# A change to a kernel

A Trainium2 kernel in raw Bass. Each change is traced through the code before it is run; then its result is given, and at the end why.

## The inputs

From the reference program:

~~~python
D_MODEL = 1024
BATCH = 1
SEQ = 1024
DEPTH = 2
GRID_W = 64
CTX_LEN = 256
RET_HEADS = 8
RET_DK = 64
RET_DV = 64
QK_WIDTH = RET_HEADS * RET_DK
RET_WIDTH = RET_HEADS * RET_DV
CONV_CH = 512
CONV_WIDTH = 31
MIX_WIDTH = RET_WIDTH + CONV_CH
D_FF = 4 * D_MODEL
CHUNK = 128
ROPE_BASE = 10000.0
LN_EPS = 1e-5
DEEPNORM_ALPHA = (2 * DEPTH) ** 0.25
DEEPNORM_BETA = (8 * DEPTH) ** -0.25
Q_OFF = 0
K_OFF = Q_OFF + QK_WIDTH
V_OFF = K_OFF + QK_WIDTH
G_OFF = V_OFF + RET_WIDTH
A_OFF = G_OFF + RET_WIDTH
B_OFF = A_OFF + CONV_CH
IN_WIDTH = B_OFF + CONV_CH
kernel_name = 'hybrid_retention_conformer_dit'
_drawn_inputs = setup_inputs
def setup_inputs(seed: int = 0) -> dict:
    key = jax.random.key(seed)
    ks = jax.random.split(key, 22)
    f32 = jnp.float32
    def nrm(k, shape, s):
        return jax.random.normal(k, shape, f32) * s
    base_rate = jnp.log(-jnp.log1p(-(2.0 ** (-5.0 - jnp.arange(RET_HEADS, dtype=f32)))))
    v_scale = jnp.ones((IN_WIDTH,), f32).at[V_OFF:G_OFF].set(DEEPNORM_BETA)
    return {
        'x': nrm(ks[0], (BATCH, SEQ, D_MODEL), 1.0),
        'c': nrm(ks[1], (BATCH, D_MODEL), 1.0),
        'ctx': nrm(ks[2], (BATCH, CTX_LEN, D_MODEL), 1.0),
        'c_ctx': nrm(ks[3], (D_MODEL,), 1.0),
        'w_ada': nrm(ks[4], (DEPTH, D_MODEL, 6 * D_MODEL), 0.5 * D_MODEL ** -0.5),
        'b_ada': nrm(ks[5], (DEPTH, 6 * D_MODEL), 0.01),
        'w_in': nrm(ks[6], (DEPTH, D_MODEL, IN_WIDTH), D_MODEL ** -0.5) * v_scale,
        'ret_log_rate_fwd': base_rate + nrm(ks[7], (DEPTH, RET_HEADS), 0.1),
        'ret_log_rate_bwd': base_rate + nrm(ks[8], (DEPTH, RET_HEADS), 0.1),
        'ret_gn_w': 1.0 + nrm(ks[9], (DEPTH, RET_WIDTH), 0.02),
        'ret_gn_b': nrm(ks[10], (DEPTH, RET_WIDTH), 0.02),
        'conv_w': nrm(ks[11], (DEPTH, CONV_WIDTH, CONV_CH), CONV_WIDTH ** -0.5),
        'conv_b': nrm(ks[12], (DEPTH, CONV_CH), 0.02),
        'conv_ln_w': 1.0 + nrm(ks[13], (DEPTH, CONV_CH), 0.02),
        'conv_ln_b': nrm(ks[14], (DEPTH, CONV_CH), 0.02),
        'w_out': nrm(ks[15], (DEPTH, MIX_WIDTH, D_MODEL), DEEPNORM_BETA * MIX_WIDTH ** -0.5),
        'ln1_w': 1.0 + nrm(ks[16], (DEPTH, D_MODEL), 0.02),
        'ln1_b': nrm(ks[17], (DEPTH, D_MODEL), 0.02),
        'w_ff1': nrm(ks[18], (DEPTH, D_MODEL, D_FF), D_MODEL ** -0.5),
        'w_ff2': nrm(ks[19], (DEPTH, D_FF, D_MODEL), DEEPNORM_BETA * D_FF ** -0.5),
        'ln2_w': 1.0 + nrm(ks[20], (DEPTH, D_MODEL), 0.02),
        'ln2_b': nrm(ks[21], (DEPTH, D_MODEL), 0.02),
    }
def setup_inputs(seed=0):
    import zlib
    import numpy as np
    out = dict(_drawn_inputs(seed))
    spreads = {}
    factors = {'b_ada': 6.312,
     'ret_log_rate_fwd': 22.648,
     'ret_log_rate_bwd': 22.712,
     'ret_gn_w': 41.925,
     'ret_gn_b': 41.938,
     'conv_b': 8.0,
     'conv_ln_w': 34.129,
     'conv_ln_b': 34.402}
    for name, (base, spread) in spreads.items():
        noise = np.random.default_rng([zlib.crc32(name.encode()), seed]).standard_normal(out[name].shape)
        drawn = base * np.exp(spread * noise) if base else spread * noise
        out[name] = jnp.asarray(drawn.astype(out[name].dtype))
    for name, factor in factors.items():
        out[name] = (out[name] * factor).astype(out[name].dtype)
    return out
~~~

## The kernel

This version passes the check below. Parts that the changes do not touch are left out, as marked.

~~~python
from contextlib import ExitStack
import numpy as np
import concourse.bass as bass
from concourse import mybir
from concourse.alu_op_type import AluOpType as ALU
F32 = mybir.dt.float32
F32R = mybir.dt.float32r
ACT = mybir.ActivationFunctionType
AX = mybir.AxisListType
P = 128
D = 1024
KT = D // P
DEPTH = 2
CTX_TILES, LAT_TILES = 2, 8
NT = CTX_TILES + LAT_TILES
NTOK = NT * P
HEADS, DK = 8, 64
PAIRS = HEADS // 2
CONV = 512
TAPS = 31
REACH = TAPS // 2
FF = 4 * D
IN_WIDTH = 6 * 512
GRID_W = 64
EPS = 1e-5
ALPHA = float((2 * DEPTH) ** 0.25)
K_SCALE = DK ** -0.5
UNIT = 1024
BLK = 256
NBLK = FF // BLK
RING = 6
IN_UNITS, OUT_UNITS = 24, 8
LAYER_UNITS = IN_UNITS + OUT_UNITS + 4 * NBLK
UT = REACH + CTX_TILES * P + 2 * REACH + LAT_TILES * P + REACH
def tiles_of(layer):
    return list(range(0 if layer < DEPTH - 1 else CTX_TILES, NT))
def chunks_of(layer):
    lat = [(CTX_TILES, 4), (CTX_TILES + 4, 4)]
    return ([(0, CTX_TILES)] if layer < DEPTH - 1 else []) + lat
GROUPS = [("AB", 0), ("AB", 1), ("Q", 0), ("AB", 2), ("Q", 1), ("AB", 3), ("Q", 2), ("Q", 3)]
UNIT_OF = {group: sum(2 if kind == "AB" else 4 for kind, _ in GROUPS[:i]) for i, group in enumerate(GROUPS)}
PROJ_BANKS = 3
ADA_FIRST = 2
ADA_OWN = list(range(ADA_FIRST, 6))
ADA_PIECES_FIRST = ADA_FIRST * KT
ADA_PIECES_OWN = len(ADA_OWN) * KT
def conv_chain(layer):
    lat = len(chunks_of(layer)) - 2
    return [(tap, r) for r in (*range(lat, lat + 2), *range(lat)) for tap in range(TAPS)]
# ... lines 50 to 58 left out
    def last_step(u):
        group = max((g for g in GROUPS if UNIT_OF[g] <= u), key=UNIT_OF.get)
        kind = group[0] if group[0] == "Q" else "BA"[u - UNIT_OF[group]]
        return max(n for n, st in enumerate(steps) if st[:2] == (kind, group[1]))
# ... lines 63 to 68 left out
    pieces = [(s, k) for s in (() if layer else ADA_OWN) for k in range(KT)]
# ... lines 70 to 160 left out
def layer_counts(l):
# ... lines 162 to 170 left out
           "cn_shift mix_hi mix_lo silu_g sq_done ln_var ln_pow ln_shift ln_act ln1_done ln2_var ln2_pow ln2_shift "
           "ln2_act ln2_done",
        n // 2: "ln_x ln_own ln2_x ln2_own",
    }
    counts = {name: k for k, names in each.items() for name in names.split()}
    counts.update(
        small_in=96 if l else 32, mod2_in=64, conv_in=80, rope_in=32, rows_in=96, gate_in=64, gate2_in=64, cv_st=64,
        tr_in=t_in + t_mlp, hi_in=t_in + t_mlp, mod_in=t_in + t_mlp, split_in=t_in + t_mlp, gn_aff=2 * n,
        proj_done=2 * conv_steps + q_tiles, post_evac=ret_steps,
        sig_done=conv_steps, glu_done=conv_steps, conv_op=4 * TAPS * runs, scan_op=2 * NT * PAIRS,
        rot_part=4 * q_tiles, rot_done=2 * q_tiles,
        z_done=2 * n, z_read=2 * n)
    for name in "qk_ready v_ready vdec_done u_done u_evac".split():
# ... lines 184 to 193 left out
def build(nc, x, c, ctx, c_ctx, w_ada, b_ada, w_in, rate_f, rate_b, gn_w, gn_b, conv_w, conv_b,
          cln_w, cln_b, w_out, ln1_w, ln1_b, w_ff1, w_ff2, ln2_w, ln2_b, const_cols, const_rope, out):
    es = ExitStack()
    with es:
        es.enter_context(nc.allow_non_contiguous_dma(reason="small per-channel columns"))
        def sb(name, shape, dt=F32):
            return es.enter_context(nc.sbuf_tensor(name, shape, dt))
        def sem(name):
            return es.enter_context(nc.semaphore(name))
        ada_d = nc.dram_tensor("ada_rows", (DEPTH, 2, 6 * D), F32, kind="Internal").ap()
        o_d = nc.dram_tensor("retention_rows", (DEPTH, NTOK, 512), F32, kind="Internal").ap()
        g_d = nc.dram_tensor("gate_rows", (DEPTH, NTOK, 512), F32, kind="Internal").ap()
        cv_d = nc.dram_tensor("conv_columns", (DEPTH, 4, P, NTOK), F32, kind="Internal").ap()
        x_d = nc.dram_tensor("residual_rows", (LAT_TILES * P, D), F32, kind="Internal").ap()
        X_WORDS, W_WORDS, H_WORDS, SLOTS = 2 * KT * NTOK, 4 * UNIT, 2 * NTOK, 2 * UNIT
        with nc.sbuf_tensor("plain_words", [P, X_WORDS + 2 * W_WORDS + 2 * H_WORDS], F32) as plain:
# ... lines 210 to 217 left out
        KEEP, Y_SIZE = 656, 6400
        WORK = KEEP + NT * D + Y_SIZE
        work = sb("work", [P, WORK])
        def carver(at, limit):
            state = [at]
            def take(*shape):
                n = int(np.prod(shape))
                piece = work[:, state[0]:state[0] + n]
                state[0] += n
                assert state[0] <= limit, (state[0], limit)
                if len(shape) == 2:
                    piece = piece.rearrange("p (a b) -> p a b", b=shape[1])
                elif len(shape) == 3:
                    piece = piece.rearrange("p (a b c) -> p a b c", b=shape[1], c=shape[2])
                return piece
            return take
# ... lines 234 to 252 left out
        XA = KEEP
        YA = XA + NT * D
        X = work[:, XA:YA].rearrange("p (t d) -> p t d", d=D)
# ... lines 256 to 284 left out
        sq = y(512)
        z_t = y(512)
        ln1_rows = work[:, YA:YA + 2 * D].rearrange("p (a b) -> p a b", b=D)
        y = carver(YA, WORK)
        gate2 = y(2, D)
        relu = y(2, 512)
        act32 = y(2, 512)
        y_t = y(2, 512)
        ln2_rows = work[:, YA + 2 * D:YA + 4 * D].rearrange("p (a b) -> p a b", b=D)
        ada_first = [plain[:, i * D:(i + 1) * D] for i in range(ADA_PIECES_FIRST)]
        H_AT = X_WORDS + 2 * W_WORDS
        ada_whole = work[:, WORK - 2 * P - D:WORK - 2 * P]
        ada_half = [plain[:, at + SLOTS:at + H_WORDS] for at in (H_AT, H_AT + H_WORDS)]
        ada_b = [work[:, WORK - 2 * P:WORK], plain[:, ADA_PIECES_FIRST * D:ADA_PIECES_FIRST * D + 2 * P]]
        banks = [es.enter_context(nc.psum_tensor(f"bank{i}", [P, 512], F32)) for i in range(8)]
        ps_proj = banks[0:PROJ_BANKS]
        ps_tr, ps_u = banks[4][:, 0:2 * P], banks[4][:, 2 * P:]
        ps_sc, ps_o = banks[5][:, 0:2 * P], banks[6]
# ... lines 303 to 309 left out
        piece_in, bias_in = sem("piece_in"), sem("bias_in")
        ada_used, ada_row, ada_st, mod_turned = sem("ada_used"), sem("ada_row"), sem("ada_st"), sem("mod_turned")
# ... lines 312 to 314 left out
        S = {name: sem(name) for name in counts}
        S.update({name: [sem(f"{name}{i}") for i in range(2)] for name in pairs})
        def counted_before(l):
            base = {name: 0 for name in S}
            for before in range(l):
                for part in layer_counts(before):
                    for name, count in part.items():
                        base[name] += count
            return base
        BEFORE = [counted_before(l) for l in range(DEPTH)]
        PLANS = [mix_in_plan(l) for l in range(DEPTH)]
        def group_of_unit(u):
            return max((g for g in GROUPS if UNIT_OF[g] <= u), key=UNIT_OF.get)
# ... lines 328 to 347 left out
        def mlp_unit_parts(l, b, s):
            if s < 2:
                src = w_ff1[l, :, bass.ds(b * BLK + s * P, P)].rearrange("(k p) n -> p k n", p=P)
            else:
                src = w_ff2[l, bass.ds(b * BLK + (s - 2) * P, P), :]
            return [(slice(0, UNIT), src)]
        def fetch(act, parity, parts):
            for cols, src in parts:
                dst = raw[:, parity, cols]
                if len(src.shape) == 3:
                    dst = dst.rearrange("p (a b) -> p a b", b=src.shape[2])
                act.dma_start(dst, src).then_inc(raw_in[parity], 32 // len(parts))
        def slot(s, part):
            if s < 4:
                return (w_hi, w_lo)[part][:, s, :]
            return (h_hi, h_lo)[part][:, :, :].rearrange("p a b -> p (a b)")[:, (s - 4) * UNIT:(s - 3) * UNIT]
        def mlp_slot(place):
            return (place + 2) % 4
        def slot_of(u):
            return u % RING if u < IN_UNITS + OUT_UNITS else mlp_slot(u - IN_UNITS - OUT_UNITS)
# ... lines 368 to 383 left out
        def slot_free(eng, l, u):
            n_in = IN_UNITS + OUT_UNITS
            if u < RING:
                if l:
                    eng.wait_ge(S["y_done"], BEFORE[l - 1]["y_done"] + 2 * len(tiles_of(l - 1)) * NBLK)
            elif u < n_in:
                unit_released(eng, l, u - RING)
            else:
                unit_released(eng, l, {0: n_in - 6, 1: n_in - 5, 2: n_in - 2, 3: n_in - 1}[u - n_in])
        def split_high(act, l, u, following):
            un = l * LAYER_UNITS + u
            act.wait_ge(raw_in[un % 2], 32 * (un // 2 + 1))
            slot_free(act, l, u)
            nc.scalar.activation(slot(slot_of(u), 0), raw[:, un % 2, :], ACT.Copy).then_inc(w_high, 1)
            if following is not None:
                if un:
                    act.wait_ge(w_ready, un)
                fetch(act, (un + 1) % 2, unit_parts(*following))
        def next_unit(l, u):
            if u + 1 < LAYER_UNITS:
                return (l, u + 1)
            return (l + 1, 0) if l + 1 < DEPTH else None
        def split_low(pool, l, u):
            un = l * LAYER_UNITS + u
            pool.wait_ge(w_high, un + 1)
            s = slot_of(u)
            nc.gpsimd.tensor_tensor(slot(s, 1), raw[:, un % 2, :], slot(s, 0).bitcast(F32), ALU.subtract).then_inc(w_ready, 1)
        def three_passes(out_ps, hi, lo, whi, wlo, first, last):
            nc.tensor.matmul(out_ps, hi, whi, start=first, stop=False)
            nc.tensor.matmul(out_ps, hi, wlo, start=False, stop=False)
            return nc.tensor.matmul(out_ps, lo, whi, start=False, stop=last)
# ... lines 415 to 426 left out
            mm.then_inc(done, 1)
        def in_chunks(l, which):
            chunks = [(0, CTX_TILES)] + chunks_of(DEPTH - 1) if which == 0 else chunks_of(l)
            return [(t0, n, k) for t0, n in chunks for k in range(KT)]
        N_IN0 = len(in_chunks(0, 0))
        def share_bank(l, i):
            order = (6, 2, 3, 4, 5) if 2 * len(tiles_of(l)) % 5 == 0 else (2, 3, 4, 5)
            return banks[order[i % len(order)]]
        def share_banks(l):
            return 5 if 2 * len(tiles_of(l)) % 5 == 0 else 4
        def tr_bank(which, j):
            return banks[((4, 5, 3, 6, 7), (6, 7, 4, 5))[which][j % (4 if which else 5)]]
        def by_vector(ln, j):
            return j % 2 == 1
        def beside_ln1(l):
            T, k, turns = tiles_of(l), 0, []
            items = in_chunks(l, 1)
            for turn in range(len(T) + 2):
                turns.append([])
                room = 8 if turn <= len(T) else KT * CTX_TILES * 2
                while k < len(items) - KT and T.index(items[k][0] + items[k][1] - 1) + 4 <= turn and sum(items[i][1] for i in turns[-1]) < room:
                    turns[-1].append(k)
                    k += 1
            assert k == len(items) - KT
            return turns
        def ada_bank(s):
            return banks[6] if s == 1 else ps_ada
        def ada_bias_rows(s, q):
            return ada_b[s == 1][32 * q:32 * q + 2, :]
        def ada_products(pe, s, k, columns):
            for q in range(4):
                mm = nc.tensor.matmul(ada_bank(s)[32 * q:32 * q + 2, 0:2 * P], cond_s[:, k, :], columns(q), start=k == 0, stop=k == KT - 1)
            mm.then_inc(ada_used, 1)
        def cond_of(t):
            return 1 if t < CTX_TILES else 0
        def ln_source_ready(eng, l, which, t_last):
            if which:
                eng.wait_ge(S["ln1_done"], BEFORE[l]["ln1_done"] + tiles_of(l).index(t_last) + 1)
            elif l:
                eng.wait_ge(S["ln2_done"], BEFORE[l - 1]["ln2_done"] + tiles_of(l - 1).index(t_last) + 1)
            else:
                eng.wait_ge(x_in[[CTX_TILES - 1, CTX_TILES + 3, NT - 1].index(t_last)], 16)
        def conv_ranges(l):
            lat = 2 * REACH + CTX_TILES * P
            runs = [(CTX_TILES * P, 512, lat), (CTX_TILES * P + 512, 512, lat + 512)]
            return ([(0, CTX_TILES * P, 0)] if l < DEPTH - 1 else []) + runs
        def has_query(l, t):
            return t in tiles_of(l)
        def queries_before(l, q):
            return sum(has_query(l, i % NT) for i in range(q))
        def row_of(l, p, t):
            T = tiles_of(l)
            return p * len(T) + T.index(t)
        block = es.enter_context(nc.Block())
        @block.sync
        def _(sp):
# ... lines 483 to 486 left out
            def ada_store(s):
                sp.wait_ge(ada_row, s + 1)
                l, j = s // 6, s % 6
                for q in range(4):
                    sp.dma_start(ada_d[l, :, j * D + q * 2 * P:j * D + (q + 1) * 2 * P], ada_bias_rows(s, q)).then_inc(ada_st, 16)
            def ada_stored(sections):
                sp.wait_ge(ada_st, 64 * (sections - ADA_FIRST))
            def ada_bias_load(s):
                l, j = s // 6, s % 6
                for q in range(4):
                    sp.dma_start(ada_bias_rows(s, q), b_ada[l, j * D + q * 2 * P:j * D + (q + 1) * 2 * P].partition_broadcast(2)).then_inc(bias_in, 16)
            def modulation(l, which, done):
                for i, sec in enumerate((0, 1, 3, 4)[2 * which:2 * which + 2]):
                    for cd in range(2):
                        sp.dma_start(modc[:, 2 * which + i, cd, :], ada_d[l, cd, sec * D:(sec + 1) * D].rearrange("(k p) -> p k", p=P)).then_inc(done, 16)
            def small_loads(l):
                if l:
                    modulation(l, 0, S["small_in"])
                for d, rate in enumerate((rate_f, rate_b)):
                    sp.dma_start(decay[:, d, :], rate[l].partition_broadcast(P)).then_inc(S["small_in"], 16)
                sp.dma_start(cb, conv_b[l].rearrange("(k p) -> p k", p=P)).then_inc(S["conv_in"], 16)
                for ct in range(4):
                    sp.dma_start(cw[:, ct, :], conv_w[l, :, ct * P:(ct + 1) * P].rearrange("w p -> p w")).then_inc(S["conv_in"], 16)
# ... lines 510 to 519 left out
            for l in range(DEPTH):
# ... lines 521 to 539 left out
                R = len(conv_ranges(l))
# ... lines 541 to 569 left out
                def residual(j):
                    t = T[j]
                    sp.wait_ge(S["mixtr_done"], s0["mixtr_done"] + j + 1)
                    if j >= 2:
                        sp.wait_ge(S["z_read"], s0["z_read"] + j - 1)
                    if l:
                        src = x_d[(t - CTX_TILES) * P:(t - CTX_TILES + 1) * P, :]
                    elif t < CTX_TILES:
                        src = ctx[0, t * P:(t + 1) * P, :]
                    else:
                        src = x[0, (t - CTX_TILES) * P:(t - CTX_TILES + 1) * P, :]
                    sp.dma_start(X[:, t, :], src).then_inc(S["res_in"][j % 2], 16)
                for j in range(n):
# ... lines 583 to 589 left out
                    if j == 1:
                        for i, r in enumerate((gn_w, gn_b, cln_w, cln_b)):
                            sp.dma_start(rows[:, i, :], r[l].partition_broadcast(P)).then_inc(S["rows_in"], 16)
                        for cd in range(2):
                            sp.dma_start(gate_row[:, cd, :], ada_d[l, cd, 2 * D:2 * D + 512].partition_broadcast(P)).then_inc(S["rows_in"], 16)
                        modulation(l, 1, S["mod2_in"])
                    if j >= 2:
# ... lines 597 to 599 left out
                for cd in range(2):
                    sp.dma_start(g_in[:, cd, :], ada_d[l, cd, 2 * D + 512:3 * D].partition_broadcast(P)).then_inc(S["gate_in"], 16)
                for i, r in enumerate((ln1_w, ln1_b)):
                    sp.dma_start(ln1_rows[:, i, :], r[l].partition_broadcast(P)).then_inc(S["gate_in"], 16)
                sp.wait_ge(S["ln1_done"], s0["ln1_done"] + n)
                for cd in range(2):
                    sp.dma_start(gate2[:, cd, :], ada_d[l, cd, 5 * D:6 * D].partition_broadcast(P)).then_inc(S["gate2_in"], 16)
                if l + 1 < DEPTH:
                    with sp.Fori(0, 6) as s:
                        sp.wait_ge(ada_st, s * 64 + 64 * len(ADA_OWN))
                        for q in range(4):
                            sp.dma_start(ada_bias_rows(ADA_FIRST, q), b_ada[l + 1, bass.ds(s * D + q * 2 * P, 2 * P)].partition_broadcast(2)).then_inc(bias_in, 16)
                        for k in range(KT):
                            sp.wait_ge(ada_used, s * KT + (6 * KT + k))
                            sp.dma_start(ada_whole, w_ada[l + 1, k * P:(k + 1) * P, bass.ds(s * D, D)]).then_inc(piece_in, 32)
                        sp.wait_ge(ada_row, s + 7)
                        for q in range(4):
                            sp.dma_start(ada_d[l + 1, :, bass.ds(s * D + q * 2 * P, 2 * P)], ada_bias_rows(ADA_FIRST, q)).then_inc(ada_st, 16)
                    ada_stored(12)
                sp.wait_ge(S["h_split"], s0["h_split"] + 2 * len(chunks_of(l)) * NBLK)
                for i, r in enumerate((ln2_w, ln2_b)):
                    sp.dma_start(ln2_rows[:, i, :], r[l].partition_broadcast(P)).then_inc(S["gate2_in"], 16)
                if l + 1 < DEPTH:
                    small_loads(l + 1)
                if l == DEPTH - 1:
                    for j, t in enumerate(T):
                        sp.wait_ge(S["ln2_done"], s0["ln2_done"] + j + 1)
                        sp.dma_start(out[0, (t - CTX_TILES) * P:(t - CTX_TILES + 1) * P, :], X[:, t, :]).then_inc(out_st, 16)
            sp.wait_ge(out_st, 16 * LAT_TILES)
        @block.tensor
        def _(pe):
# ... lines 631 to 640 left out
            def transpose_step(l, which, j):
                s0, base = BEFORE[l], N_IN0 * which
                t0, n, k = in_chunks(l, which)[j]
                if k == 0:
                    ln_source_ready(pe, l, which, t0 + n - 1)
                nb = 4 if which else 5
                if j >= nb:
                    pe.wait_ge(S["mod_in"], s0["mod_in"] + base + j - nb + 1)
                for i in range(n):
                    mm = nc.tensor.transpose(tr_bank(which, j)[:, i * P:(i + 1) * P], X[:, t0 + i, k * P:(k + 1) * P], ident)
                mm.then_inc(S["tr_in"], 1)
            for l in range(DEPTH):
# ... lines 653 to 769 left out
                    if j < n:
                        pe.wait_ge(S["z_read"], s0["z_read"] + n + j - 1)
                        project(pe, l, IN_UNITS + 4, T[j], ps_z[j % 2][:, :], j == 0, j == n - 1, S["z_done"])
                    for i in steps_now:
                        transpose_step(l, 1, i)
                chunks = chunks_of(l)
                HB, YB, NY = 2 * len(chunks), 2 * n, share_banks(l)
                u0 = l * LAYER_UNITS + IN_UNITS + OUT_UNITS
                def hidden(b, ci, first):
                    t0, nt = chunks[ci]
                    for f in range(2):
                        j = 2 * ci + f
                        if ci == 0:
                            pe.wait_ge(w_ready, b * 4 + (u0 + f + 1))
                        if j >= 2 or not first:
                            pe.wait_ge(S["relu_done"], s0["relu_done"] + b * HB + (j - 1))
                        cols = slice(t0 * P, (t0 + nt) * P)
                        for k in range(KT):
                            wc = slice(k * P, (k + 1) * P)
                            o = banks[j % 2][:, 0:nt * P]
                            if first and f == 0:
                                pe.wait_ge(S["split_in"], s0["split_in"] + N_IN0 + KT * ci + k + 1)
                            nc.tensor.matmul(o, slot(mlp_slot(f), 0)[:, wc], x_hi[:, k, cols], start=k == 0, stop=False)
                            nc.tensor.matmul(o, slot(mlp_slot(f), 0)[:, wc], x_lo[:, k, cols], start=False, stop=False)
                            mm = nc.tensor.matmul(o, slot(mlp_slot(f), 1)[:, wc], x_hi[:, k, cols], start=False, stop=k == KT - 1)
                        mm.then_inc(S["h_done"], 1)
                def share(b, first):
                    for ti, t in enumerate(T):
                        for half in range(2):
                            yi = 2 * ti + half
                            if yi == 0:
                                pe.wait_ge(w_ready, b * 4 + (u0 + 4))
                            for ci, (t0, _) in enumerate(chunks):
                                if t == t0 and half == 0:
                                    pe.wait_ge(S["h_split"], s0["h_split"] + b * HB + 2 * (ci + 1))
                            if yi >= NY or not first:
                                pe.wait_ge(S["y_read"], s0["y_read"] + b * YB + (yi - NY + 1))
                            for f in range(2):
                                wc = slice(half * 512, (half + 1) * 512)
                                cols = slice(t * P, (t + 1) * P)
                                mm = three_passes(share_bank(l, yi)[:, :], h_hi[:, f, cols], h_lo[:, f, cols],
                                                  slot(mlp_slot(2 + f), 0)[:, wc], slot(mlp_slot(2 + f), 1)[:, wc], f == 0, f == 1)
                            mm.then_inc(S["y_done"], 1)
                for ci in range(len(chunks)):
                    if ci == len(chunks) - 1:
                        for i in range(KT * ci, KT * (ci + 1)):
                            transpose_step(l, 1, i)
                    hidden(0, ci, True)
                def ada_piece(s, k):
                    pe.wait_ge(piece_in, s * (32 * KT) + 32 * (ADA_PIECES_OWN + k + 1))
                    if k == 0:
                        pe.wait_ge(ada_row, s + 6)
                    ada_products(pe, 6, k, lambda q: ada_whole[:, q * 2 * P:(q + 1) * 2 * P])
                share(0, True)
                if l == 0:
                    with pe.Fori(0, 6) as s:
                        for half in range(2):
                            b = s * 2 + (half + 1)
                            for ci in range(len(chunks)):
                                hidden(b, ci, False)
                                ada_piece(s, 4 * half + ci)
                            share(b, False)
                            ada_piece(s, 4 * half + 3)
                with pe.Fori(1 if l else 13, NBLK) as b:
                    for ci in range(len(chunks)):
                        hidden(b, ci, False)
                    share(b, False)
        @block.scalar
        def _(act):
# ... lines 839 to 841 left out
            def normalise(l, ln, j):
                t = tiles_of(l)[j]
                act.wait_ge(S[ln + "_shift"], BEFORE[l][ln + "_shift"] + j + 1)
                nc.scalar.activation(X[:, t, :], X[:, t, :], ACT.Identity, bias=shift[:, j % 2, :], scale=rs[:, j % 2, :]).then_inc(S[ln + "_act"], 1)
            def load(l, u):
                split_high(act, l, u, next_unit(l, u))
            def ada_piece_load(s, k):
                l, j = s // 6, s % 6
                for half in range(2):
                    at = j * D + half * 512
                    act.dma_start(ada_half[half], w_ada[l, k * P:(k + 1) * P, at:at + 512]).then_inc(piece_in, 16)
            def modulate_step(l, which, j):
                s0, base = BEFORE[l], N_IN0 * which
                t0, n, k = in_chunks(l, which)[j]
                act.wait_ge(S["tr_in"], s0["tr_in"] + base + j + 1)
                if j >= 2:
                    act.wait_ge(S["split_in"], s0["split_in"] + base + j - 1)
                cd = cond_of(t0)
                nc.scalar.activation(mod32[:, j % 2, 0:n * P], tr_bank(which, j)[:, 0:n * P], ACT.Identity,
                                     bias=modc[:, 2 * which, cd, k:k + 1], scale=modc[:, 2 * which + 1, cd, k:k + 1]).then_inc(S["mod_in"], 1)
            for l in range(DEPTH):
# ... lines 863 to 879 left out
                R = len(conv_ranges(l))
# ... lines 881 to 966 left out
                for st in range(n + 2):
# ... lines 968 to 978 left out
                    if 0 <= j < n:
                        act.wait_ge(S["mixtr_done"], s0["mixtr_done"] + j + 1)
                        for half in range(2):
                            dst = x_hi[:, 4 * half:4 * half + 4, T[j] * P:(T[j] + 1) * P]
                            last = nc.scalar.activation(dst, banks[half][:, :].rearrange("p (a b) -> p a b", b=P), ACT.Copy)
                        last.then_inc(S["mix_hi"], 1)
                    if st < n:
                        act.wait_ge(S["conv_aff"], s0["conv_aff"] + st + 1)
# ... lines 987 to 1000 left out
                HB, YB = 2 * len(chunks), 2 * n
                u0 = l * LAYER_UNITS + IN_UNITS + OUT_UNITS
                def hidden(b, j, first=False):
                    nt = chunks[j // 2][1]
                    act.wait_ge(S["h_done"], s0["h_done"] + b * HB + (j + 1))
                    if j >= 2 or not first:
                        act.wait_ge(S["h_sq"], s0["h_sq"] + b * HB + (j - 1))
                    nc.scalar.activation(relu[:, j % 2, 0:nt * P], banks[j % 2][:, 0:nt * P], ACT.Relu).then_inc(S["relu_done"], 1)
                def next_weights(b, next_fetches):
                    for sl, following in enumerate(next_fetches):
                        if sl == 2:
                            act.wait_ge(S["y_done"], s0["y_done"] + b * YB + YB)
                        un = u0 + 4 + sl
                        act.wait_ge(raw_in[un % 2], b * 64 + 32 * (un // 2 + 1))
                        nc.scalar.activation(slot(mlp_slot(sl), 0), raw[:, un % 2, :], ACT.Copy).then_inc(w_high, 1)
                        if following is not None:
                            act.wait_ge(w_ready, b * 4 + un)
                            fetch(act, (un + 1) % 2, following)
                def rest_of(b):
                    return [mlp_unit_parts(l, b, place) for place in (1, 2, 3)]
# ... lines 1021 to 1046 left out
        def _(pool):
# ... lines 1048 to 1051 left out
            for l in range(DEPTH):
# ... lines 1053 to 1118 left out
                def layer_norm_part(ln, done, ln_rows):
                    for st in range(n + 2):
                        if st < n:
                            pool.wait_ge(S[ln + "_var"], s0[ln + "_var"] + st + 1)
                            if st >= 2:
                                pool.wait_ge(S[ln + "_act"], s0[ln + "_act"] + st - 1)
                            nc.gpsimd.tensor_tensor(rs[:, st % 2, :], mv[:, st % 2, 1:2], neg_half[:, 0:1], ALU.pow).then_inc(S[ln + "_pow"], 1)
                        if st >= 2:
                            j = st - 2
                            xt = X[:, T[j], :]
                            if by_vector(ln, j):
                                pool.wait_ge(S[ln + "_x"], s0[ln + "_x"] + sum(by_vector(ln, i) for i in range(j + 1)))
                            else:
                                pool.wait_ge(S[ln + "_act"], s0[ln + "_act"] + j + 1)
                                nc.gpsimd.tensor_tensor(xt, xt, ln_rows[:, 0, :], ALU.mult).then_inc(S[ln + "_own"], 1)
                                pool.wait_ge(S[ln + "_own"], s0[ln + "_own"] + j // 2 + 1)
                            nc.gpsimd.tensor_tensor(xt, xt, ln_rows[:, 1, :], ALU.add).then_inc(done, 1)
                pool.wait_ge(S["gate_in"], s0["gate_in"] + 64)
                layer_norm_part("ln", S["ln1_done"], ln1_rows)
                for u in (2, 3):
                    split_low(pool, l, IN_UNITS + OUT_UNITS + u)
                u0 = l * LAYER_UNITS + IN_UNITS + OUT_UNITS
                def mlp_block(b, units):
                    for sl in range(units):
                        un = u0 + 4 + sl
                        pool.wait_ge(w_high, b * 4 + (un + 1))
                        nc.gpsimd.tensor_tensor(slot(mlp_slot(sl), 1), raw[:, un % 2, :], slot(mlp_slot(sl), 0).bitcast(F32), ALU.subtract).then_inc(w_ready, 1)
                with pool.Fori(0, NBLK - 1) as b:
                    mlp_block(b, 4)
                pool.wait_ge(S["gate2_in"], s0["gate2_in"] + 64)
                layer_norm_part("ln2", S["ln2_done"], ln2_rows)
        @block.vector
        def _(dve):
            chained = [0]
            def link(ins):
                chained[0] += 1
                ins.then_inc(dve_chain, 1)
                dve.wait_ge(dve_chain, chained[0])
            def ada_bias(s):
                dve.wait_ge(ada_used, KT * (s + 1))
                dve.wait_ge(bias_in, 64 * max(s + 1, ADA_FIRST))
                for q in range(4):
                    row = ada_bias_rows(s, q)
                    last = nc.vector.tensor_tensor(row, ada_bank(s)[32 * q:32 * q + 2, 0:2 * P], row, ALU.add)
                last.then_inc(ada_row, 1)
            for s in range(ADA_FIRST):
                ada_bias(s)
            def split_step(l, which, j):
                s0, base = BEFORE[l], N_IN0 * which
                t0, n, k = in_chunks(l, which)[j]
                cols = slice(t0 * P, (t0 + n) * P)
                m32 = mod32[:, j % 2, 0:n * P]
                dve.wait_ge(S["mod_in"], s0["mod_in"] + base + j + 1)
                nc.vector.tensor_copy(x_hi[:, k, cols], m32).then_inc(S["hi_in"], 1)
                dve.wait_ge(S["hi_in"], s0["hi_in"] + base + j + 1)
                nc.vector.tensor_tensor(x_lo[:, k, cols], m32, x_hi[:, k, cols].bitcast(F32), ALU.subtract).then_inc(S["split_in"], 1)
            def row_stats(par, t, done):
                for half in range(2):
                    nc.vector.bn_stats(bn[:, par, 6 * half:6 * half + 6], X[:, t, half * 512:(half + 1) * 512]).then_inc(dve_chain, 1)
                chained[0] += 2
                dve.wait_ge(dve_chain, chained[0])
                link(nc.vector.bn_aggr(mv[:, par, :], bn[:, par, :]))
                nc.vector.tensor_scalar(mv[:, par, 1:2], mv[:, par, 1:2], EPS, None, ALU.add).then_inc(done, 1)
            def ln_shift(l, j, ln):
                dve.wait_ge(S[ln + "_pow"], BEFORE[l][ln + "_pow"] + j + 1)
                nc.vector.scalar_tensor_tensor(shift[:, j % 2, :], mv[:, j % 2, 0:1], -1.0, rs[:, j % 2, :], ALU.mult, ALU.mult).then_inc(S[ln + "_shift"], 1)
            def ln_weight(l, j, ln, ln_rows):
                if by_vector(ln, j):
                    dve.wait_ge(S[ln + "_act"], BEFORE[l][ln + "_act"] + j + 1)
                    xt = X[:, tiles_of(l)[j], :]
                    nc.vector.tensor_tensor(xt, xt, ln_rows[:, 0, :], ALU.mult).then_inc(S[ln + "_x"], 1)
            for l in range(DEPTH):
# ... lines 1191 to 1213 left out
                R = len(runs)
                F_ORDER = list(range(NT))
                B_ORDER = [1, 0] + list(range(NT - 1, CTX_TILES - 1, -1))
# ... lines 1217 to 1302 left out
                for st in range(n + 3):
# ... lines 1304 to 1337 left out
                    if 0 <= j < n:
# ... lines 1339 to 1343 left out
                        last.then_inc(S["mix_lo"], 1)
                dve.wait_ge(S["gate_in"], s0["gate_in"] + 64)
                dve.wait_ge(S["mod2_in"], s0["mod2_in"] + 64)
                nc.vector.tensor_scalar(modc[:, 3, :, :], modc[:, 3, :, :], 1.0, None, ALU.add).then_inc(S["one_added"], 1)
                for st, steps_now in enumerate(beside_ln1(l)):
                    if st < n:
                        dve.wait_ge(S["z_done"], s0["z_done"] + n + st + 1)
                        nc.vector.tensor_tensor(z_t, banks[2 + st % 2][:, :], g_in[:, cond_of(T[st]), :], ALU.mult).then_inc(S["z_read"], 1)
                        dve.wait_ge(S["z_read"], s0["z_read"] + n + st + 1)
                        link(nc.vector.scalar_tensor_tensor(X[:, T[st], 512:D], X[:, T[st], 512:D], ALPHA, z_t, ALU.mult, ALU.add))
# ... lines 1354 to 1360 left out
                chunks = chunks_of(l)
                HB, YB = 2 * len(chunks), 2 * n
                def hidden(b, j, first):
                    t0, nt = chunks[j // 2]
                    cols = slice(t0 * P, (t0 + nt) * P)
                    w = nt * P
                    a32 = act32[:, j % 2, 0:w]
                    dve.wait_ge(S["relu_done"], s0["relu_done"] + b * HB + (j + 1))
                    if j >= 2 or not first:
                        dve.wait_ge(S["h_split"], s0["h_split"] + b * HB + (j - 1))
                    rl = relu[:, j % 2, 0:w]
                    nc.vector.tensor_tensor(a32, rl, rl, ALU.mult).then_inc(S["h_sq"], 1)
                    dve.wait_ge(S["h_sq"], s0["h_sq"] + b * HB + (j + 1))
                    if j == 0 and not first:
                        dve.wait_ge(S["y_done"], s0["y_done"] + b * YB)
                    nc.vector.tensor_copy(h_hi[:, j % 2, cols], a32).then_inc(S["h_high"], 1)
                    dve.wait_ge(S["h_high"], s0["h_high"] + b * HB + (j + 1))
                    nc.vector.tensor_tensor(h_lo[:, j % 2, cols], a32, h_hi[:, j % 2, cols].bitcast(F32), ALU.subtract).then_inc(S["h_split"], 1)
                def share(b, first, last=False):
                    for ti, t in enumerate(T):
                        if first:
                            if ti == 0:
                                dve.wait_ge(S["gate2_in"], s0["gate2_in"] + 32)
                            dve.wait_ge(S["scaled"], s0["scaled"] + ti + 1)
                        for half in range(2):
                            yi = 2 * ti + half
                            hc = slice(half * 512, (half + 1) * 512)
                            dve.wait_ge(S["y_done"], s0["y_done"] + b * YB + (yi + 1))
                            if yi >= 2 or not first:
                                dve.wait_ge(S["y_add"], s0["y_add"] + b * YB + (yi - 1))
                            nc.vector.tensor_tensor(y_t[:, yi % 2, :], share_bank(l, yi)[:, :], gate2[:, cond_of(t), hc], ALU.mult).then_inc(S["y_read"], 1)
                            dve.wait_ge(S["y_read"], s0["y_read"] + b * YB + (yi + 1))
                            nc.vector.tensor_tensor(X[:, t, hc], X[:, t, hc], y_t[:, yi % 2, :], ALU.add).then_inc(S["y_add"], 1)
                        if last:
                            dve.wait_ge(S["y_add"], s0["y_add"] + b * YB + 2 * (ti + 1))
                            row_stats(ti % 2, t, S["ln2_var"])
                            if ti >= 1:
                                ln_shift(l, ti - 1, "ln2")
                            if ti == 2:
                                dve.wait_ge(S["gate2_in"], s0["gate2_in"] + 64)
                            if ti >= 2:
                                ln_weight(l, ti - 2, "ln2", ln2_rows)
                for ci in range(len(chunks)):
                    if ci == len(chunks) - 1:
                        for i in range(KT * ci, KT * (ci + 1)):
                            split_step(l, 1, i)
# ... lines 1407 to 1409 left out
                if l == 0:
                    with dve.Fori(0, 6) as s:
                        for half in range(2):
# ... lines 1413 to 1415 left out
                            share(b, False)
                        dve.wait_ge(ada_used, s * KT + 7 * KT)
                        dve.wait_ge(bias_in, s * 64 + 64 * 7)
                        for q in range(4):
                            row = ada_bias_rows(ADA_FIRST, q)
                            last = nc.vector.tensor_tensor(row, ps_ada[32 * q:32 * q + 2, 0:2 * P], row, ALU.add)
                        last.then_inc(ada_row, 1)
                with dve.Fori(1 if l else 13, NBLK - 1) as b:
                    for j in range(HB):
# ... lines 1425 to 1432 left out
INPUTS = ["x", "c", "ctx", "c_ctx", "w_ada", "b_ada", "w_in", "ret_log_rate_fwd", "ret_log_rate_bwd",
          "ret_gn_w", "ret_gn_b", "conv_w", "conv_b", "conv_ln_w", "conv_ln_b", "w_out", "ln1_w", "ln1_b",
          "w_ff1", "w_ff2", "ln2_w", "ln2_b"]
def kernel(**inputs):
    import concourse.bacc as bacc
    from concourse.bass_utils import run_bass_kernel_spmd
    nc = bacc.Bacc("TRN2", target_bir_lowering=False, num_devices=1)
    arrays = {name: np.ascontiguousarray(inputs[name]) for name in INPUTS}
    arrays.update(shape_constants())
    args = [nc.dram_tensor(f"in_{name}", a.shape, mybir.dt.from_np(a.dtype), kind="ExternalInput").ap() for name, a in arrays.items()]
    out = nc.dram_tensor("out", (1, LAT_TILES * P, D), F32, kind="ExternalOutput").ap()
    build(nc, *args, out)
    result = run_bass_kernel_spmd(nc, [{f"in_{name}": a for name, a in arrays.items()}], core_ids=[0])
    return result.results[0]["out"]
~~~

## The check

Each version is built for the chip and then run in the instruction-level simulator with its race detector on. The run must end, and the outputs must be finite and agree with the reference within bounds. A version can fail by a data race, a semaphore race, a deadlock, NaN or inf, wrong values, a read of memory that it has not written, or a refusal by the build. The simulator fills memory that was never written with NaN and refuses most reads of bytes that still belong to an earlier tile.

## Change 1, to the kernel above

~~~diff
--- before.py
+++ after.py
@@ -288,12 +288,12 @@
         y = carver(YA, WORK)
         gate2 = y(2, D)
         relu = y(2, 512)
-        act32 = y(2, 512)
+        y(D)
         y_t = y(2, 512)
-        ln2_rows = work[:, YA + 2 * D:YA + 4 * D].rearrange("p (a b) -> p a b", b=D)
+        ada_whole = work[:, YA + 2 * D:YA + 6 * D].rearrange("p (a b) -> p a b", a=2)[:, :, D:2 * D]
+        ln2_rows = ada_whole
         ada_first = [plain[:, i * D:(i + 1) * D] for i in range(ADA_PIECES_FIRST)]
         H_AT = X_WORDS + 2 * W_WORDS
-        ada_whole = work[:, WORK - 2 * P - D:WORK - 2 * P]
         ada_half = [plain[:, at + SLOTS:at + H_WORDS] for at in (H_AT, H_AT + H_WORDS)]
         ada_b = [work[:, WORK - 2 * P:WORK], plain[:, ADA_PIECES_FIRST * D:ADA_PIECES_FIRST * D + 2 * P]]
         banks = [es.enter_context(nc.psum_tensor(f"bank{i}", [P, 512], F32)) for i in range(8)]
@@ -430,10 +430,11 @@
             return [(t0, n, k) for t0, n in chunks for k in range(KT)]
         N_IN0 = len(in_chunks(0, 0))
         def share_bank(l, i):
-            order = (6, 2, 3, 4, 5) if 2 * len(tiles_of(l)) % 5 == 0 else (2, 3, 4, 5)
+            order = (6, 2, 3, 4, 5) if 2 * len(tiles_of(l)) % 5 == 0 else (2, 3, 4, 5, 6, 7)
             return banks[order[i % len(order)]]
-        def share_banks(l):
-            return 5 if 2 * len(tiles_of(l)) % 5 == 0 else 4
+        def share_reuse(l, i):
+            m = 2 * len(tiles_of(l))
+            return next(k for k in range(1, m + 1) if share_bank(l, (i - k) % m) is share_bank(l, i))
         def tr_bank(which, j):
             return banks[((4, 5, 3, 6, 7), (6, 7, 4, 5))[which][j % (4 if which else 5)]]
         def by_vector(ln, j):
@@ -605,18 +606,27 @@
                 for cd in range(2):
                     sp.dma_start(gate2[:, cd, :], ada_d[l, cd, 5 * D:6 * D].partition_broadcast(P)).then_inc(S["gate2_in"], 16)
                 if l + 1 < DEPTH:
-                    with sp.Fori(0, 6) as s:
+                    def ada_pair(s, k):
+                        for i in range(2):
+                            sp.dma_start(ada_whole[:, i, :], w_ada[l + 1, (k + i) * P:(k + i + 1) * P, bass.ds(s * D, D)]).then_inc(piece_in, 32)
+                    def ada_section(s, last):
                         sp.wait_ge(ada_st, s * 64 + 64 * len(ADA_OWN))
                         for q in range(4):
                             sp.dma_start(ada_bias_rows(ADA_FIRST, q), b_ada[l + 1, bass.ds(s * D + q * 2 * P, 2 * P)].partition_broadcast(2)).then_inc(bias_in, 16)
-                        for k in range(KT):
+                        for k in range(2, KT, 2):
                             sp.wait_ge(ada_used, s * KT + (6 * KT + k))
-                            sp.dma_start(ada_whole, w_ada[l + 1, k * P:(k + 1) * P, bass.ds(s * D, D)]).then_inc(piece_in, 32)
+                            ada_pair(s, k)
+                        sp.wait_ge(ada_used, s * KT + 7 * KT)
+                        if not last:
+                            ada_pair(s + 1, 0)
                         sp.wait_ge(ada_row, s + 7)
                         for q in range(4):
                             sp.dma_start(ada_d[l + 1, :, bass.ds(s * D + q * 2 * P, 2 * P)], ada_bias_rows(ADA_FIRST, q)).then_inc(ada_st, 16)
+                    ada_pair(0, 0)
+                    with sp.Fori(0, 5) as s:
+                        ada_section(s, False)
+                    ada_section(5, True)
                     ada_stored(12)
-                sp.wait_ge(S["h_split"], s0["h_split"] + 2 * len(chunks_of(l)) * NBLK)
                 for i, r in enumerate((ln2_w, ln2_b)):
                     sp.dma_start(ln2_rows[:, i, :], r[l].partition_broadcast(P)).then_inc(S["gate2_in"], 16)
                 if l + 1 < DEPTH:
@@ -773,7 +783,7 @@
                     for i in steps_now:
                         transpose_step(l, 1, i)
                 chunks = chunks_of(l)
-                HB, YB, NY = 2 * len(chunks), 2 * n, share_banks(l)
+                HB, YB = 2 * len(chunks), 2 * n
                 u0 = l * LAYER_UNITS + IN_UNITS + OUT_UNITS
                 def hidden(b, ci, first):
                     t0, nt = chunks[ci]
@@ -793,8 +803,10 @@
                             nc.tensor.matmul(o, slot(mlp_slot(f), 0)[:, wc], x_lo[:, k, cols], start=False, stop=False)
                             mm = nc.tensor.matmul(o, slot(mlp_slot(f), 1)[:, wc], x_hi[:, k, cols], start=False, stop=k == KT - 1)
                         mm.then_inc(S["h_done"], 1)
-                def share(b, first):
+                def share(b, first, pieces=None):
                     for ti, t in enumerate(T):
+                        if pieces and ti == n // 2:
+                            ada_visit(*pieces)
                         for half in range(2):
                             yi = 2 * ti + half
                             if yi == 0:
@@ -802,8 +814,8 @@
                             for ci, (t0, _) in enumerate(chunks):
                                 if t == t0 and half == 0:
                                     pe.wait_ge(S["h_split"], s0["h_split"] + b * HB + 2 * (ci + 1))
-                            if yi >= NY or not first:
-                                pe.wait_ge(S["y_read"], s0["y_read"] + b * YB + (yi - NY + 1))
+                            if yi >= share_reuse(l, yi) or not first:
+                                pe.wait_ge(S["y_read"], s0["y_read"] + b * YB + (yi - share_reuse(l, yi) + 1))
                             for f in range(2):
                                 wc = slice(half * 512, (half + 1) * 512)
                                 cols = slice(t * P, (t + 1) * P)
@@ -815,11 +827,12 @@
                         for i in range(KT * ci, KT * (ci + 1)):
                             transpose_step(l, 1, i)
                     hidden(0, ci, True)
-                def ada_piece(s, k):
-                    pe.wait_ge(piece_in, s * (32 * KT) + 32 * (ADA_PIECES_OWN + k + 1))
+                def ada_visit(s, k):
+                    pe.wait_ge(piece_in, s * (32 * KT) + 32 * (ADA_PIECES_OWN + k + 2))
                     if k == 0:
                         pe.wait_ge(ada_row, s + 6)
-                    ada_products(pe, 6, k, lambda q: ada_whole[:, q * 2 * P:(q + 1) * 2 * P])
+                    for i in range(2):
+                        ada_products(pe, 6, k + i, lambda q: ada_whole[:, i, q * 2 * P:(q + 1) * 2 * P])
                 share(0, True)
                 if l == 0:
                     with pe.Fori(0, 6) as s:
@@ -827,9 +840,9 @@
                             b = s * 2 + (half + 1)
                             for ci in range(len(chunks)):
                                 hidden(b, ci, False)
-                                ada_piece(s, 4 * half + ci)
-                            share(b, False)
-                            ada_piece(s, 4 * half + 3)
+                                if ci == 1:
+                                    ada_visit(s, 4 * half)
+                            share(b, False, (s, 4 * half + 2))
                 with pe.Fori(1 if l else 13, NBLK) as b:
                     for ci in range(len(chunks)):
                         hidden(b, ci, False)
@@ -1004,7 +1017,7 @@
                     nt = chunks[j // 2][1]
                     act.wait_ge(S["h_done"], s0["h_done"] + b * HB + (j + 1))
                     if j >= 2 or not first:
-                        act.wait_ge(S["h_sq"], s0["h_sq"] + b * HB + (j - 1))
+                        act.wait_ge(S["h_split"], s0["h_split"] + b * HB + (j - 1))
                     nc.scalar.activation(relu[:, j % 2, 0:nt * P], banks[j % 2][:, 0:nt * P], ACT.Relu).then_inc(S["relu_done"], 1)
                 def next_weights(b, next_fetches):
                     for sl, following in enumerate(next_fetches):
@@ -1364,12 +1377,9 @@
                     t0, nt = chunks[j // 2]
                     cols = slice(t0 * P, (t0 + nt) * P)
                     w = nt * P
-                    a32 = act32[:, j % 2, 0:w]
+                    a32 = relu[:, j % 2, 0:w]
                     dve.wait_ge(S["relu_done"], s0["relu_done"] + b * HB + (j + 1))
-                    if j >= 2 or not first:
-                        dve.wait_ge(S["h_split"], s0["h_split"] + b * HB + (j - 1))
-                    rl = relu[:, j % 2, 0:w]
-                    nc.vector.tensor_tensor(a32, rl, rl, ALU.mult).then_inc(S["h_sq"], 1)
+                    nc.vector.tensor_tensor(a32, a32, a32, ALU.mult).then_inc(S["h_sq"], 1)
                     dve.wait_ge(S["h_sq"], s0["h_sq"] + b * HB + (j + 1))
                     if j == 0 and not first:
                         dve.wait_ge(S["y_done"], s0["y_done"] + b * YB)
~~~

### Trace

1. Hunks in order.
 - Layout: `act32` goes; `y(D)` reserves its words; `ada_whole` becomes a [128, 2, 1024] view and `ln2_rows` is the same view.
 - `share_bank`: layer 1 uses banks 2 to 7; `share_reuse` replaces `share_banks`.
 - Sync: w_ada pieces load in pairs, the last section is peeled, and the `h_split` wait before `ln2_rows` is removed. `piece_in`, `ada_used`, `gate2_in`.
 - Tensor: `share` waits by `share_reuse`; `ada_visit` does two pieces, one visit midway in `share`.
 - Scalar: `hidden` waits on `h_split` instead of `h_sq`.
 - Vector: the square is in place in `relu`; one `h_split` wait goes.

2. Layout, in words from YA: gate2 0..2048, relu 2048..3072, reserve 3072..4096, y_t 4096..5120. `work[:, YA + 2 * D:YA + 6 * D]` split in two rows of 2048, columns D to 2D, gives 3072..4096 and 5120..6144. `ada_b[0]` is 6144..6400. All are disjoint, and the total stays 6400. Rows [:, i, :] are contiguous 1024-word runs, legal for DMA, for matmul moving operands and for Pool. This closes on the arithmetic.

3. Banks. Layer 0 has 20 shares, and 20 % 5 == 0 keeps five banks; `share_reuse` is 5 everywhere, as before. Layer 1 has 16 shares: yi 0..5 use banks 2..7, 6..11 repeat, and 12..15 use 2..5. For a later block, yi=0 has previous use 12, reuse 4, and waits `b*16 - 3`, the thirteenth read of block b-1. yi=4 (bank 6) has previous use 10, reuse 10, and waits `b*16 - 5`, the eleventh read. yi=6 has reuse 6 and waits `b*16 + 1`. In block 0, yi=6 waits for one read and yi=4 for none. The counts are exact, and `is` compares the same list elements.

4. Could bank 6 or 7 still hold a transpose when layer 1's first share writes it? `tr_bank(1, j)` uses 6, 7, 4, 5, read by ScalarE into mod32. PE's last `hidden(0, ci, True)` waits `split_in` up to `N_IN0 + KT * ci + k + 1`, which follows all the `mod_in` reads. That closes it. Ada products run in layer 0 only, so the added banks do not meet them.

5. Pairs. `ada_pair(0, 0)` is issued after `ln1_done` reaches n. The 32 own pieces account for 1024 of `piece_in`; visit (0, 0) waits 32*(32+2)=1088, the count after both DMAs. At s=0 Sync waits `ada_used` 50, 52, 54 before pairs 2, 4, 6, then 56 before pair (1, 0). Each visit makes two increments, so no pair is overwritten while read. At s=4 the last step loads section 5's first pair, and `ada_section(5, True)` waits 90, 92, 94, 96 and loads no seventh section. PE visits k = 0, 2 in one block and 4, 6 in the next, with `start` at k=0 and `stop` at 7. Both pieces are required before either is read, so a mixed count cannot pass.

6. Does the first pair lack the old `ada_used` 48 wait? Its words are not those of `ada_half`, which is in `plain`. Its increments could mix with ScalarE's own pieces only if those were unfinished. The sections' earlier store and wait lines are partly left out, but gate2 reads section 5's stored row before the pair is issued, and that row depends on all own pieces. No fault is shown there.

7. Deadlock over ada: PE's visit (s, 0) waits `ada_row` s+6. VectorE makes that increment after the second block's `share`, from `ada_used` (s-1)*8+56 already reached by visit (s-1, 6), and from bias rows Sync loaded at the section's start. It needs nothing from the new block. The mid-share visit follows whole matmul groups and waits for a pair released by the preceding visit. It runs on.

8. In-place square. ScalarE at j waits `h_split` b*HB + j - 1, item j-2 of the same parity; HB is 6 or 4, so parity carries over blocks. `h_split` is raised by the subtract, the last read of `a32`. VectorE's own removed wait is implied: `relu_done` for j follows it. The square's completion is waited on through `h_sq` before the copy. At j=2 the new wait includes VectorE's `y_done` wait at j=0, but `h_done` of this block already follows the earlier block's shares on PE. Neither a race nor a cycle appears.

9. The removed wait: `sp.wait_ge(S["h_split"], ...)` formerly stood between the gate2 loads and the `ln2_rows` loads. For the memory it is no longer needed: among the MLP's buffers `ln2_rows` shares words with `ada_whole` only, and in layer 0 `ada_used` 96 and `ada_stored(12)` precede the load. In layer 1 earlier users of those words belong to phases before `ln1_done`; their carving is left out.

10. Did it order anything else? All four DMAs increment `gate2_in`: two for gate2 (32 in total), two for `ln2_rows` (to 64). VectorE's first share waits `dve.wait_ge(S["gate2_in"], s0["gate2_in"] + 32)` and takes 32 as meaning gate2 has landed. In layer 0, `ln2_rows` is still issued late: `ada_stored(12)` needs section rows that VectorE makes after `share(0, True)`, hence after that wait.

11. In layer 1, `if l + 1 < DEPTH` is false. After `ln1_done` Sync issues gate2 cd=0, gate2 cd=1, `ln2_w`, `ln2_b` with no wait between. So four DMAs are in flight on one semaphore, up to 64 above base, and VectorE waits for 32. Can queue order save it? The Trainium skill's DMA page says completion is not FIFO per issuing engine, and that with two DMAs in flight on one semaphore early engine increments of the later fill the count. With, say, 24 from gate2 and 8 from `ln2_w`, the wait passes while gate2 rows are still landing; `share` then reads `gate2[:, cond_of(t), hc]`. Layer 1 uses cd=0, the first DMA, but that too can be incomplete.

12. Is there another wait holding the later DMAs? The printed lines between the loads contain none in layer 1, and the `ln2_rows` waits for 64 (VectorE at ti=2, Pool) come later and are sound, because 64 is the full count. The first `+ 32` wait is the broken one.

13. `small_loads(1)` also moves earlier within layer 0's MLP. It writes modc entries 0 and 1, decay, cb, cw, whose layer 0 uses belong to projection, retention and convolution. Their placement is left out; no certain fault is visible.

14. Ranking: the layer 1 `gate2_in` wait at 32 can be met by different increments on every schedule, since nothing orders `ln2_rows` loads after it. The consequent early gate2 read is only possible, depending on timing. The forecast is a semaphore race on `gate2_in` in layer 1; the banks, pairs and in-place square hold.

Verdict before the run: it fails with a semaphore race (chance of passing: 5 in 100).

### Result

The version failed with a semaphore race.

~~~text
SemaphoreRace: DVE (I-18258) waits for semaphore $173 gate2_in >= 96, which can be met by SP (I-772) (incremented it to 80), SP (I-773) (incremented it to 96) and also by SP (I-774) (incremented it to 112), SP (I-775) (incremented it to 128): on hardware the wait may pass after either.
~~~

## Trying a fix

Steps 11 and 12 found this: layer 1's base is 64, DVE's `+ 32` wait is 96, I-772 and I-773 load gate2, I-774 and I-775 load `ln2_rows`. Sync must see both gate2 loads complete first; waiting for `gate2_in` there keeps the early load.

~~~diff
--- before.py
+++ after.py
@@ -628,4 +628,5 @@
                     ada_section(5, True)
                     ada_stored(12)
+                sp.wait_ge(S["gate2_in"], s0["gate2_in"] + 32)
                 for i, r in enumerate((ln2_w, ln2_b)):
                     sp.dma_start(ln2_rows[:, i, :], r[l].partition_broadcast(P)).then_inc(S["gate2_in"], 16)
~~~

Sync now issues the `ln2_rows` loads only after both gate2 loads have raised `gate2_in` by their full 32, so 96 in layer 1 has one meaning, and 128 stays the full count. The new wait depends only on DMAs already issued, so it adds no cycle. The risk is a later fault in layer 1 that the stop hid: the early `ln2_rows` write, the six-bank shares or the new reuse counts. The traced arithmetic supports all three. Chance of passing: 88 in 100.

The patched version passed the check.

The run confirms that Sync's wait for both gate2 loads ends the semaphore race, and that nothing later in layer 1 fails in the simulator; the patched version was not run on a chip. It cures the fault and gives up only the overlap of the gate2 and `ln2_rows` loads in layer 1. "Sync must see both gate2 loads complete first" is too strong: a separate semaphore for `ln2_rows` would also serve. The base 64, the 96 and the instruction numbers come from the counts and the message, not from steps 11 and 12.

## Why change 1 failed

The deleted wait had protected these lines: it demanded the `h_split` total for all `NBLK` blocks, and block 1's first `h_split` waits for all of block 0's `y_done`. PE can raise the later of those only after `y_read` increments from VectorE's first `share`, which stand after the `+ 32` wait. VectorE's call of that first `share` is on left-out lines. The deciding rule is in the Trainium skill's DMA page, which reports stale reads on trn2 when two DMAs in flight share a semaphore. A chip could read unfinished gate2 rows; not run.

The trace in hindsight. The forecast was right. Step 11 decided it, after step 10 had separated layer 0. The recounts hold: the layer 1 reuse distances (4, 10, 6), the 1088 for visit (0, 0), and the `ada_used` waits 50 to 56 and 90 to 96.

Steps 6, 9 and 13 rested partly on left-out lines. The patched version keeps the bank order, the paired pieces, the in-place square and the early `small_loads(1)`, so its pass settles those doubts for the simulator only.

To carry over. When a change removes a wait between DMA issues, check every semaphore those DMAs share: a wait for a partial total is sound only if the later DMAs cannot be issued before that wait has passed, or before the increments it counts have all arrived, on each layer's path separately.
